# A change to a kernel

A Trainium2 kernel in Tile. Each change is traced through the code before it is run; then its result is given, and at the end why.

## The inputs

From the reference program:

~~~python
D_MODEL = 1024
BATCH = 1
SEQ = 2048
DEPTH = 1
HEAD_DIM = 64
ATT_WIDTH = D_MODEL // 2
N_ATT_HEADS = ATT_WIDTH // HEAD_DIM
DIL_PATTERNS = ((128, 1), (512, 4), (2048, 16))
POOL_WIDTH = D_MODEL - ATT_WIDTH
POOL_WINDOWS = (2, 4, 8, 16)
N_POOL_GROUPS = len(POOL_WINDOWS)
POOL_GROUP_DIM = POOL_WIDTH // N_POOL_GROUPS
IN_WIDTH = 3 * ATT_WIDTH + POOL_WIDTH
MIX_WIDTH = ATT_WIDTH + POOL_WIDTH
D_FF = ((8 * D_MODEL // 3 + 127) // 128) * 128
CONV_WIDTH = 3
PLE_DIM = 256
EPS = 1e-6
kernel_name = "hybrid_dilated_attn_multiscale_pool_block"
_drawn_inputs = setup_inputs
def setup_inputs(seed: int = 0) -> dict:
    key = jax.random.key(seed)
    ks = jax.random.split(key, 20)
    f32 = jnp.float32
    def nrm(k, shape, scale):
        return jax.random.normal(k, shape, f32) * scale
    return {
        "x": nrm(ks[0], (BATCH, SEQ, D_MODEL), 1.0),
        "p": nrm(ks[1], (DEPTH, BATCH, SEQ, PLE_DIM), 1.0),
        "ln_mix": 1.0 + nrm(ks[2], (DEPTH, D_MODEL), 0.02),
        "w_in": nrm(ks[3], (DEPTH, D_MODEL, IN_WIDTH), D_MODEL ** -0.5),
        "pool_w": nrm(ks[4], (DEPTH, N_POOL_GROUPS, POOL_GROUP_DIM, POOL_GROUP_DIM), POOL_GROUP_DIM ** -0.5),
        "pool_scale": 1.0 + nrm(ks[5], (DEPTH, POOL_WIDTH), 0.1),
        "w_out": nrm(ks[6], (DEPTH, MIX_WIDTH, D_MODEL), MIX_WIDTH ** -0.5),
        "ln_ffn": 1.0 + nrm(ks[7], (DEPTH, D_MODEL), 0.02),
        "w_up": nrm(ks[8], (DEPTH, D_MODEL, 2 * D_FF), D_MODEL ** -0.5),
        "conv_w": nrm(ks[9], (DEPTH, CONV_WIDTH, 2 * D_FF), CONV_WIDTH ** -0.5),
        "conv_b": nrm(ks[10], (DEPTH, 2 * D_FF), 0.02),
        "w_down": nrm(ks[11], (DEPTH, D_FF, D_MODEL), D_FF ** -0.5),
        "ln_ple": 1.0 + nrm(ks[12], (DEPTH, D_MODEL), 0.02),
        "w_ple_gate": nrm(ks[13], (DEPTH, D_MODEL, D_MODEL), D_MODEL ** -0.5),
        "w_ple": nrm(ks[14], (DEPTH, PLE_DIM, D_MODEL), PLE_DIM ** -0.5),
        "ln_final": 1.0 + nrm(ks[15], (D_MODEL,), 0.02),
    }
def setup_inputs(seed=0):
    import zlib
    import numpy as np
    out = dict(_drawn_inputs(seed))
    spreads = {}
    factors = {'ln_mix': 4.524, 'ln_ffn': 4.694, 'conv_b': 4.798, 'ln_ple': 8.0, 'ln_final': 2.861}
    for name, (base, spread) in spreads.items():
        noise = np.random.default_rng([zlib.crc32(name.encode()), seed]).standard_normal(out[name].shape)
        drawn = base * np.exp(spread * noise) if base else spread * noise
        out[name] = __import__('jax').numpy.asarray(drawn.astype(out[name].dtype))
    for name, factor in factors.items():
        out[name] = (out[name] * factor).astype(out[name].dtype)
    return out
~~~

## The kernel

This version passes the check below. Parts that the changes do not touch are left out, as marked.

~~~python
import itertools
import math
from contextlib import ExitStack
import concourse.bass as bass
import concourse.tile as tile
from concourse import mybir
from concourse.masks import make_identity
from concourse._compat import with_exitstack
F32 = mybir.dt.float32
F32R = mybir.dt.float32r
AF = mybir.ActivationFunctionType
ALU = mybir.AluOpType
PSUM = bass.MemoryType.PSUM
DRAM = bass.MemoryType.DRAM
P = 128
D = 1024
KD = D // P
S = 2048
H = 8
DH = 64
NPAIR = H // 2
FF = 2816
NF = FF // P
CH = 512
# ... lines 25 to 37 left out
CFG = {"tt": 2, "ee": 2, 'ord': [['B', 0], ['G', 0], ['M', 0], ['h', 2], ['N', 0], ['F', 0], ['nm', 0], ['p', 7], ['o', 8], ['ne', 0], ['V', 6], ['fm', 0], ['l', 2], ['W', 6], ['S', 1], ['fe', 0], ['T', 1]], 'perm': [3, 1, 2, 0], 'fp': [[0], [1], [2], [3]], 'np': [[0, -1], [1], [2], [3]], 'm': [9, 10, 13, 4, 6, 7]}
class Shared:
    pass
def fp(ap):
    return ap.bitcast(F32)
def rdma(nc, dst, src):
    nc.sync.dma_start(fp(dst) if dst.dtype == F32R else dst, fp(src) if src.dtype == F32R else src)
class Ticker:
    def __init__(self):
        self.todo = []
    def later(self, n, fn):
        self.todo.append([n, fn])
    def tick(self):
        due = []
        for e in self.todo:
            e[0] -= 1
            if e[0] <= 0:
                due.append(e)
        for e in due:
            self.todo.remove(e)
            e[1]()
    def flush(self):
        while self.todo:
            self.tick()
def split(nc, hi, lo, src, low=None):
    nc.scalar.copy(hi, src)
    (low or nc.gpsimd).tensor_tensor(lo, src, fp(hi), op=ALU.subtract)
def mm3(nc, ps, wh, wl, ah, al, first, last, again=False):
    nc.tensor.matmul(ps, wh, ah, start=first, stop=False, skip_group_check=again)
    nc.tensor.matmul(ps, wh, al, start=False, stop=False, skip_group_check=again)
    nc.tensor.matmul(ps, wl, ah, start=False, stop=last, skip_group_check=again)
# ... lines 69 to 109 left out
def add_square(nc, pool, acc, src, first, nsq=1, tile=None, eng=None):
# ... lines 111 to 113 left out
    else:
        sq = fp(tile("sq")) if tile else pool.tile([P, CH], F32, tag="sq", bufs=nsq, name="sq")
        if eng:
            eng.tensor_tensor(sq[:, :n], src, src, op=ALU.mult)
        else:
            nc.scalar.activation(sq[:, :n], src, AF.Square)
        nc.vector.tensor_tensor(acc[:, :n], acc[:, :n], sq[:, :n], op=ALU.add)
def normed(nc, g, hi, lo, src, inv, col, eng=None):
    gain = g.vec[:, col : col + 1]
    (eng or nc.vector).tensor_tensor(src, src, inv, op=ALU.mult)
    nc.scalar.activation(hi, src, AF.Copy, scale=gain)
    nc.vector.scalar_tensor_tensor(lo, src, gain, fp(hi), op0=ALU.mult, op1=ALU.subtract)
ACFG = dict(nk=3, sc=5, ml=[[1,3,5,11],[1,3,5,7]], pq=[], ph=[1,2,4,8], fi=1, mn=[1,2],ld=4, lu=2, la=3, a0=1, low=[[[1, 0], [1, 1], [1, 1], [0, 0]], [[0, 0]] * 4, [[0, 0]] * 4], man=("PE", "ACT", "DVE", "POOL"))
EN = dict(PE=mybir.EngineType.PE, ACT=mybir.EngineType.Activation, DVE=mybir.EngineType.DVE, POOL=mybir.EngineType.Pool)
def phase_project(tc, g, xT, w_in, pool_w, rcnt):
# ... lines 129 to 132 left out
    with ExitStack() as ctx:
        wres = ctx.enter_context(tc.tile_pool(name="a_w", bufs=1, reuse_waits="tile"))
        sb = ctx.enter_context(tc.tile_pool(name="a_sb", bufs=1, reuse_waits="tile"))
# ... lines 136 to 147 left out
        def fetch(c, grp, k):
            i = (grp * KD + k) % 3 if c == 0 and grp < 3 else 0
            tag, bufs = (("raw", 3), ("wuh", 3), ("wul", 3))[i]
            raw = sb.tile([P, 512], F32R if i else F32, tag=tag, bufs=bufs, name=f"wr{grp}_{k}")
            raw = fp(raw) if i else raw
            nc.sync.dma_start(raw, w_in[k * P : (k + 1) * P, grp * 512 : (grp + 1) * 512])
            return raw
        def load_w(pool, raw, grp, k, tag, bufs, low=None):
            hi = pool.tile([P, 512], F32R, tag=tag + "h", bufs=bufs, name=f"wh{grp}_{k}")
            lo = pool.tile([P, 512], F32R, tag=tag + "l", bufs=bufs, name=f"wl{grp}_{k}")
# ... lines 158 to 163 left out
        held = {}
        def loads(c):
# ... lines 166 to 169 left out
            for hf in range(2):
                xt = sb.tile([P, 4, CH], F32, tag="x", bufs=2, name=f"x{c}_{hf}")
                m = 2 if c == 0 else 4
                for a in range(0, 4, m):
                    ka = slice(4 * hf + a, 4 * hf + a + m)
# ... lines 175 to 187 left out
        def norm_a(st, k):
            xk = st.xs[k][:, : st.n]
            nc.vector.tensor_tensor(xk, xk, st.inv[:, : st.n], op=ALU.mult)
        def norm_b(st, k):
# ... lines 192 to 194 left out
            st.hn.append((hi[:, :n], lo[:, :n]))
            gain = g.vec[:, V_MIX + k : V_MIX + k + 1]
            nc.scalar.activation(hi[:, :n], st.xs[k][:, :n], AF.Copy, scale=gain)
            st.low = lambda: nc.vector.scalar_tensor_tensor(
                lo[:, :n], st.xs[k][:, :n], gain, fp(hi[:, :n]), op0=ALU.mult, op1=ALU.subtract
# ... lines 200 to 204 left out
        def fetch_to(i):
            while fetched[0] < len(wants) and wants[fetched[0]][0] <= i:
                _, c, grp, k = wants[fetched[0]]
# ... lines 208 to 210 left out
        def ahead(i):
            while done[0] < len(wants) and wants[done[0]][0] <= i:
# ... lines 213 to 217 left out
                raw = raws.pop((c, grp, k))
# ... lines 219 to 230 left out
        for c, (t0, n) in enumerate(chunks):
            cs = slice(t0, t0 + n)
            final = c == len(chunks) - 1
            nxt = None
            for gi, grp in enumerate((0, 1, 2, 3) if not final else (0, 1, 3, 2)):
                if gi == 2 and not final:
                    tk.later(2, lambda st=nxt: scale(st))
                    tk.later(5, lambda st=nxt: spread_(st))
                nt = 4 if grp != 2 else n // P
                ps = [psum.tile([P, CH], F32, tag="b1", name=f"z{c}_{grp}_{j}") for j in range(nt)]
                apart = final and grp == 2
                for k in range(KD if not apart else 0):
# ... lines 243 to 248 left out
                    ah, al = cur.hn[k]
                    for j in range(nt):
                        js = slice(j * P, (j + 1) * P)
                        if grp == 2:
                            mm3(nc, ps[j], ah[:, js], al[:, js], wh, wl, k == 0, k == KD - 1)
                        else:
                            mm3(nc, ps[j][:, :n], wh[:, js], wl[:, js], ah, al, k == 0, k == KD - 1)
                    tk.tick()
# ... lines 257 to 286 left out
                def by_inv():
                    if unscaled:
                        pu = ps[unscaled.pop(0)][:, :n]
                        nc.vector.tensor_tensor(pu, pu, inv, op=ALU.mult)
                by_inv()
                for j in range(nt):
                    if apart:
                        for k in range(KD):
                            js = slice(j * P, (j + 1) * P)
                            ah, al = cur.hn[k]
                            mm3(nc, ps[j], ah[:, js], al[:, js], *held[grp, k], k == 0, k == KD - 1)
                            if k % 4 == 3:
                                tk.tick()
# ... lines 300 to 302 left out
                    if grp == 0:
                        hi, lo = zpair("q", n)
                        nc.scalar.activation(hi, pj, AF.Copy, scale=QSCALE)
                        nc.vector.scalar_tensor_tensor(lo, pj, QSCALE, fp(hi), op0=ALU.mult, op1=ALU.subtract)
                        rdma(nc, g.qh[j][:, cs], hi)
                        rdma(nc, g.ql[j][:, cs], lo)
                    elif grp == 1:
                        hi, lo = (by_residue(z) for z in zpair("k", n))
                        nc.scalar.copy(hi, pr)
                        nc.vector.tensor_tensor(lo, pr, fp(hi), op=ALU.subtract)
                        rdma(nc, residues(g.kk[j][:, 0], t0, n), hi)
                        rdma(nc, residues(g.kk[j][:, 1], t0, n), lo)
                    elif grp == 2:
                        vt = sb.tile([P, H, 2, DH], F32R, tag="vt", bufs=NV, name="vt")
                        pv = ps[j].rearrange("p (h d) -> p h d", h=H)
                        if c == 0:
                            sc = cur.pw[:, j : j + 1]
                            nc.scalar.activation(vt[:, :, 0, :], pv, AF.Copy, scale=sc)
                            nc.vector.scalar_tensor_tensor(
                                vt[:, :, 1, :], pv, sc, fp(vt[:, :, 0, :]), op0=ALU.mult, op1=ALU.subtract
                            )
                        else:
                            nc.scalar.copy(vt[:, :, 0, :], pv)
                            nc.vector.tensor_tensor(vt[:, :, 1, :], pv, fp(vt[:, :, 0, :]), op=ALU.subtract)
                        for dst in (g.vn[t0 // P + j], g.vf[:, t0 // P + j]):
                            (nc.gpsimd if final else nc.sync).dma_start(
                                fp(dst.rearrange("r j h a d -> j r (h a d)")), fp(vt.rearrange("p h a d -> p (h a d)"))
# ... lines 330 to 339 left out
def pool_branch(nc, g, sb, psum, c, q, ps, t0, n, tail, rc, pw_h, pw_l, zpair, final):
    HALO = 15
    w = WINDOWS[q]
    cs = slice(t0, t0 + n)
# ... lines 344 to 351 left out
    def means():
        cur, first, have, i = u, 0, 1, 0
        while have < w:
# ... lines 355 to 357 left out
            eng.tensor_tensor(
                nxt[:, first : HALO + n], cur[:, first : HALO + n], cur[:, first - have : HALO + n - have], op=ALU.add
# ... lines 360 to 363 left out
        if c == 0:
            nc.vector.tensor_tensor(dl[:, :16], dl[:, :16], rc[:, q, :], op=ALU.mult)
            nc.vector.tensor_tensor(dl[:, :16], dl[:, :16], uu[:, :16], op=ALU.subtract)
            nc.vector.scalar_tensor_tensor(dl[:, 16:], dl[:, 16:], 1.0 / w, uu[:, 16:], op0=ALU.mult, op1=ALU.subtract)
        else:
            nc.vector.scalar_tensor_tensor(dl, dl, 1.0 / w, uu, op0=ALU.mult, op1=ALU.subtract)
        dh, dlo = zpair("d", n)
        nc.scalar.copy(dh, dl)
        def rest():
            nc.vector.tensor_tensor(dlo, dl, fp(dh), op=ALU.subtract)
            g.ticker.later(1 if final else ACFG["fi"], lambda: finish(dh, dlo))
        if final:
            rest()
        else:
            g.ticker.later(1, rest)
    def finish(dh, dlo):
        py = psum.tile([P, CH], F32, tag="py", name="py")[:, :n]
        mm3(nc, py, pw_h[:, q, :], pw_l[:, q, :], dh, dlo, True, True)
        sc = g.vec[:, V_PS + q : V_PS + q + 1]
        hi, lo = zpair("m", n)
        def emit():
            nc.scalar.activation(hi, py, AF.Copy, scale=sc)
            nc.vector.scalar_tensor_tensor(lo, py, sc, fp(hi), op0=ALU.mult, op1=ALU.subtract)
            nc.gpsimd.dma_start(fp(g.mh[4 + q][:, cs]), fp(hi))
            nc.gpsimd.dma_start(fp(g.ml[4 + q][:, cs]), fp(lo))
        g.ticker.later(1, emit)
    g.ticker.later(ACFG["ml"][1 if final else 0][q], means)
# ... lines 391 to 399 left out
def phase_attention(tc, g, mx, near_b, far_b):
# ... lines 401 to 403 left out
    with ExitStack() as ctx:
        sb = ctx.enter_context(tc.tile_pool(name="b_sb", bufs=1, reuse_waits="tile"))
        ps_n = ctx.enter_context(tc.tile_pool(name="b_n", bufs=1, space=PSUM, reuse_waits="tile"))
# ... lines 407 to 409 left out
        heads, steps, groups, pairs = {}, {}, {}, {}
        def load_qk(h):
            t = heads[h] = Shared()
            pr, e = h // 2, h % 2
            rows = slice(DH * e, DH * e + DH)
# ... lines 415 to 432 left out
        def load_v(pr, which, q):
            v = sb.tile([P, 4, 2, P], F32R, tag=which, bufs=4, name=f"{which}_{pr}_{q}")
# ... lines 435 to 438 left out
        def begin(s):
            h, n = divmod(s, NQ)
            if s % (2 * NQ) == 0:
                pt = pairs[h // 2] = Shared()
                pt.st1 = mx.tile([P, 2, 2, NQ], F32, tag="st1", bufs=2, name="st1")
                pt.st3 = mx.tile([P, 4, 2, 2, 4], F32, tag="st3", bufs=2, name="st3")
                pt.s1 = mx.tile([P, S], F32, tag="s1", bufs=2, name="s1")
                pt.s3 = mx.tile([P, 4, CH], F32, tag="s3", bufs=2, name="s3")
            st = steps[s] = Shared()
            st.n = n = n - n % 4 + CFG["perm"][n % 4]
            st.t, st.pt, st.e = heads[h], pairs[h // 2], h % 2
# ... lines 450 to 452 left out
            st.ns, st.fs = slice(256 - st.wn, 256), slice(256, 256 + st.wf)
            st.nm1, st.nm3 = st.pt.st1[:, 0, st.e, n : n + 1], st.pt.st3[:, st.r, 0, st.e, st.i : st.i + 1]
            st.d1, st.d3 = st.pt.st1[:, 1, st.e, n : n + 1], st.pt.st3[:, st.r, 1, st.e, st.i : st.i + 1]
            st.tt = sb.tile([P, 768], F32, tag="tt", bufs=CFG["tt"], name="tt")
            st.ee = sb.tile([P, 768], F32, tag="ee", bufs=CFG["ee"], name="ee")
        def far_scores(s):
# ... lines 459 to 462 left out
            cl = slice(st.i * P, (st.i + 1) * P)
            nc.tensor.matmul(st.fv, t.qr[:, st.r, cl], keys, start=True, stop=False)
            nc.tensor.matmul(st.fv, t.qlr[:, st.r, cl], keys, start=False, stop=True)
        def near_scores(s):
            st = steps[s]
            t, n = st.t, st.n
            if s == 0:
                near_bank.append(ps_n.tile([P, CH], F32, tag="n", name="sn"))
            st.nv = near_bank[0][:, (s % 2) * 256 : (s % 2) * 256 + st.wn]
            keys = tokens(t.ks, n) if st.nb == 1 else two_tiles(t.ks, n)
            qs = slice(n * P, (n + 1) * P)
            nc.tensor.matmul(st.nv, t.qhh[:, qs], keys, start=True, stop=False, skip_group_check=True)
            nc.tensor.matmul(st.nv, t.qll[:, qs], keys, start=False, stop=True, skip_group_check=True)
        def near_max(s):
            st = steps[s]
            nc.vector.tensor_tensor_reduce(
                st.tt[:, st.ns], st.nv, st.t.nb[:, 256 - st.wn :], 1.0, BIG, ALU.add, ALU.min, st.nm1
            )
        def far_max(s):
            st = steps[s]
            nc.vector.tensor_tensor_reduce(
                st.tt[:, st.fs], st.fv, st.t.fb[:, 512 - st.wf :], 1.0, BIG, ALU.add, ALU.min, st.nm3
# ... lines 485 to 491 left out
        def turn(s):
# ... lines 493 to 497 left out
            for b in range(2 - st.nb, 2 + st.nf):
                bs = slice(b * P, (b + 1) * P)
# ... lines 500 to 512 left out
        def low(s):
            st = steps.pop(s)
            nc.vector.tensor_tensor(st.dl, st.src, fp(st.dh), op=ALU.subtract)
        def near_pv(gi, kbs, first):
            gr, q0 = groups[gi], 4 * (gi % 4)
            for kb in kbs:
                if q0 + kb < 0:
                    continue
                m0, m1 = max(0, kb), min(3, kb + 1)
                b0, b1 = 4 * m0 + kb + 1, 4 * m1 + kb + 1
                kt = q0 + kb
                for pt in (gr.h, gr.l):
                    nc.tensor.matmul(
                        gr.o[1][:, m0 * P : (m1 + 1) * P],
                        vals[gi // 8, "v1", kt // 4][:, kt % 4, gi // 4 % 2, :],
                        pt[:, b0 : b1 + 1 : 4, :],
                        start=first,
                        stop=False,
                        skip_group_check=True,
                    )
                    first = False
        def far_pv(gi, kbs, first):
            gr = groups[gi]
            for kb in kbs:
                for pt in (gr.h, gr.l):
                    nc.tensor.matmul(
                        gr.o[0][:, kb * P :],
                        vals[gi // 8, "v3", gi % 4][:, kb, gi // 4 % 2, :],
                        pt[:, 6 * kb + 2 : 18 + kb : 5, :],
                        start=first,
                        stop=False,
# ... lines 544 to 550 stand in the diff
            mine = slice(DH * e, DH * e + DH)
            other = slice(DH * (1 - e), DH * (1 - e) + DH)
            return e, mine, other, pt.s1[:, q * CH : (q + 1) * CH] if near else pt.s3[:, q, :]
# ... lines 554 to 573 stand in the diff
            if part % 2 == 0:
                gr.__dict__.setdefault("o", []).append(ps_o.tile([P, CH], F32, tag="o", name="o"))
            if part < 2:
                far_pv(gi, CFG["fp"][2 * part], part == 0)
            else:
                near_pv(gi, CFG["np"][2 * part - 4], part == 2)
        def values_b(v):
            gi, part = v // 4, v % 4
            if part < 2:
                far_pv(gi, CFG["fp"][2 * part + 1], False)
            else:
                near_pv(gi, CFG["np"][2 * part - 3], False)
        def fold(v):
            gi, part = v // 4, v % 4
            if part == 1 and gi < LAST:
                copy_out(nc.scalar.copy, gi, False)
        def folded(v):
            gi, part = v // 4, v % 4
            if part % 2 and gi >= LAST:
                add_out(gi, part == 3)
            elif part == 3:
                copy_out(nc.vector.tensor_copy, gi, True)
            if part == 3:
                groups.pop(gi)
        def stats(s):
            if (s + 1) % (2 * NQ) == 0:
                pr = s // (2 * NQ)
                if pr < NPAIR - 1:
                    mix_stats(nc, g, mx, ps_t, pr, pairs[pr])
                else:
                    last_near(nc, g, mx, ps_t, pairs[pr])
        def mix(s):
            for pr in range(NPAIR - 1):
                d = s - (pr + 1) * 2 * NQ
                if d == 1:
                    mix_stats_store(nc, g, pr, pairs[pr])
                if d == 4:
                    mix_stats_load(nc, g, mx, pr, pairs[pr])
                if d == CFG["m"][0]:
                    mix_lift(nc, g, mx, pairs[pr])
# ... lines 614 to 625 stand in the diff
            nc.vector.tensor_copy(sel[:, c], g.ident[:8, c : 8 : NCH, None].to_broadcast([8, 2, DH]))
        with tc.manual_schedule(engines=set(EN.values())):
            for dst, src in load_qk(0):
                rdma(nc, dst, src)
            for q in range(4):
                for which in ("v3", "v1"):
                    rdma(nc, *load_v(0, which, q))
            queue = []
            stages = {
                "F": far_scores, "N": near_scores, "fm": far_max, "nm": near_max, "fe": far_exp, "ne": near_exp,
                "T": turn, "h": high, "l": low, "V": values, "W": values_b, "S": stats, "M": mix, "o": fold, "p": folded, "B": begin, "G": shifts
            }
            for s in range(NS + 10):
                if s < NS:
# ... lines 640 to 646 stand in the diff
                            rdma(nc, *load_v(pr, *V_STEPS[s - 2 * NQ * (pr - 1)]))
                if s == NS + 2:
                    last_far(nc, g, mx, ps_t, pairs[NPAIR - 1])
                    pieces = pairs[NPAIR - 1].pieces = last_weights(nc, mx, pairs[NPAIR - 1])
                for nm, lag in CFG["ord"]:
                    if 0 <= s - lag < NS or nm in "MG":
                        stages[nm](s - lag)
                for _ in range({NS + 3: 3, NS + 4: 2, NS + 5: 1}.get(s, 0)):
                    next(pieces)
    pairs[NPAIR - 1].sel = sel
    return pairs[NPAIR - 1]
def mix_stats(nc, g, sb, psum, pr, pt):
    tp = psum.tile([P, 1024], F32, tag="t", name="tps")
    nc.tensor.transpose(tp[:64, :P], pt.st1.rearrange("p a e n -> p (a e n)"), g.ident)
    far = tp[:16, CH:].rearrange("p (c r) -> p r c", r=4)
    for r in range(4):
        nc.tensor.transpose(far[:, r, :], pt.st3[:, r].rearrange("p a e i -> p (a e i)"), g.ident)
    sx = sb.tile([64, P], F32, tag="sx", name="sx")
    nc.vector.tensor_copy(sx, tp[:64, :P])
    sy = sb.tile([16, CH], F32, tag="sy", name="sy")
    nc.vector.tensor_copy(sy, tp[:16, CH:])
    pt.sx, pt.sy = sx, sy
def mix_stats_store(nc, g, pr, pt):
# ... lines 670 to 673 left out
    pt.sn = sb.tile([P, 2, 2, 16], F32, tag="sn", name="sn")
    pt.sf = sb.tile([P, 2, 2, 16], F32, tag="sf", name="sf")
# ... lines 676 to 683 left out
def last_near(nc, g, sb, psum, pt):
# ... lines 685 to 692 left out
    pt.near = [sb.tile([16, CH], F32, tag="sy", name="nr")[:8], sb.tile([P, CH], F32, tag="m3", bufs=1, name="nr")[:8]]
    for a in range(2):
        nc.vector.tensor_copy(pt.near[a], near[:8, a * CH : (a + 1) * CH])
def last_far(nc, g, sb, psum, pt):
# ... lines 697 to 701 left out
    pt.far = [sb.tile([8, CH], F32, tag="fr", bufs=2, name="fr") for _ in range(2)]
    for a in range(2):
        nc.scalar.copy(pt.far[a], far[:8, a * CH : (a + 1) * CH])
def last_weights(nc, sb, pt):
    both = (pt.near, pt.far)
    lo = sb.tile([P, CH], F32, tag="m1", bufs=1, name="lo")[:8]
    nc.vector.tensor_tensor(lo, pt.near[0], pt.far[0], op=ALU.min)
    yield
    for mx_, _ in both:
        nc.vector.tensor_tensor(mx_, lo, mx_, op=ALU.subtract)
    yield
    for ex, _ in both:
        nc.scalar.activation(ex, ex, AF.Exp)
    yield
    for ex, dn in both:
        nc.vector.tensor_tensor(dn, ex, dn, op=ALU.mult)
    yield
    nc.vector.tensor_tensor(lo, pt.near[1], pt.far[1], op=ALU.add)
    yield
    nc.vector.reciprocal(lo, lo)
    yield
    pt.w = []
    for ex, _ in both:
        hi, low = (sb.tile([P, CH], F32R, tag=f"wb{y}", bufs=2, name=f"w{y}")[:8] for y in range(2))
        nc.vector.tensor_tensor(ex, ex, lo, op=ALU.mult)
        nc.scalar.copy(hi, ex)
        nc.vector.tensor_tensor(low, ex, fp(hi), op=ALU.subtract)
        pt.w.append((hi, low))
    yield
def last_fetch(nc, ps, pt, c):
# ... lines 732 to 735 left out
    pt.__dict__.setdefault("wb", {})[c] = [ps[:, x * CH : (x + 1) * CH] for x in range(2)]
def mix_lift(nc, g, sb, pt):
    sn, st3 = pt.sn, pt.sf
    lo = sb.tile([P, 2, 16], F32, tag="lo", name="lo")
    nc.vector.tensor_tensor(lo, sn[:, 0], st3[:, 0], op=ALU.min)
    pt.wts = sb.tile([P, 2, 2, 16], F32, tag="wts", name="wts")
    ex = sb.tile([P, 2, 2, 16], F32, tag="ex", name="ex")
    nc.vector.tensor_tensor(ex[:, 0], lo, sn[:, 0], op=ALU.subtract)
    nc.vector.tensor_tensor(ex[:, 1], lo, st3[:, 0], op=ALU.subtract)
    nc.scalar.activation(pt.wts, ex, AF.Exp)
def mix_weights(nc, g, sb, pr, pt):
    sn, st3, wts = pt.sn, pt.sf, pt.wts
    dn = sb.tile([P, 2, 2, 16], F32, tag="dn", name="dn")
    nc.vector.tensor_tensor(dn[:, 0], wts[:, 0], sn[:, 1], op=ALU.mult)
    nc.vector.tensor_tensor(dn[:, 1], wts[:, 1], st3[:, 1], op=ALU.mult)
    nc.vector.tensor_tensor(dn[:, 0], dn[:, 0], dn[:, 1], op=ALU.add)
    rs = sb.tile([P, 2, 16], F32, tag="rs", name="rs")
    nc.vector.reciprocal(rs, dn[:, 0])
    nc.vector.tensor_tensor(wts, wts, rs[:, None, :, :].to_broadcast([P, 2, 2, 16]), op=ALU.mult)
    nc.gpsimd.dma_start(
        g.wd[pr].rearrange("ae (i r) -> i ae r", r=16), wts.rearrange("p a e r -> p (a e) r")
    )
def mix_fetch(nc, g, sb, q, pr, pt, c, bufs=2):
    cs = slice(c * CH, (c + 1) * CH)
    wb = []
    for a in range(2):
        w = sb.tile([P, CH], F32, tag=f"wb{a}", bufs=bufs, name=f"wb{a}")
        q.dma_start(w, g.wd[pr][2 * a : 2 * a + 2, None, cs].to_broadcast([2, DH, CH]))
        wb.append(w)
    pt.__dict__.setdefault("wb", {})[c] = wb
def mix_products(nc, g, sb, eng, pt, c):
    cs = slice(c * CH, (c + 1) * CH)
    wb = pt.wb.pop(c)
    m1 = sb.tile([P, CH], F32, tag="m1", bufs=1, name="m1")
    m3 = sb.tile([P, CH], F32, tag="m3", bufs=1, name="m3")
    eng.tensor_tensor(m1, pt.s1[:, cs], wb[0], op=ALU.mult)
    eng.tensor_tensor(
        m3.rearrange("p (i r) -> p i r", r=4),
        pt.s3.rearrange("p r i -> p i r")[:, c * P : c * P + P, :],
        wb[1].rearrange("p (i r) -> p i r", r=4),
        op=ALU.mult,
# ... lines 777 to 782 stand in the diff
def mix_store(nc, g, sb, eng, q, pr, pt, c):
    cs = slice(c * CH, (c + 1) * CH)
    hi = sb.tile([P, CH], F32R, tag="ah", bufs=3, name="ah")
    lo = sb.tile([P, CH], F32R, tag="al", bufs=3, name="al")
    mix_split(nc, eng, pt, hi, lo)
    def store():
        q.dma_start(fp(g.mh[pr][:, cs]), fp(hi))
        q.dma_start(fp(g.ml[pr][:, cs]), fp(lo))
    return store
def phase_rest(tc, g, mxs, mx, last_pair, xT, pT, w_out, w_up, w_down, w_gate, w_ple, outT):
    nc = tc.nc
    tk = g.ticker
    NW = 5
    with ExitStack() as ctx:
        sb = ctx.enter_context(tc.tile_pool(name="c_sb", bufs=1, reuse_waits="tile"))
        ps = Shared()
        def open_banks(i):
            st = ExitStack()
            ps.two = st.enter_context(tc.tile_pool(name=f"c_ps2{i}", bufs=2, space=PSUM, reuse_waits="tile"))
            ps.one = st.enter_context(tc.tile_pool(name=f"c_ps1{i}", bufs=4, space=PSUM, reuse_waits="tile"))
            return st
        def bank(name):
            return ps.one.tile([P, CH], F32, tag="b1", name=name)
# ... lines 806 to 830 left out
        cb = cctx.enter_context(tc.tile_pool(name="c_c", bufs=1, reuse_waits="tile"))
# ... lines 832 to 841 left out
        with tc.manual_schedule(engines={EN["DVE"], EN["ACT"]}):
            load_wo(ks[0])
            next(last_pair.pieces)
# ... lines 845 to 870 left out
        def sums_t(i, pool=None):
            if i < len(turns):
# ... lines 873 to 880 left out
                eng.tensor_tensor(t13[:, :CH], r0[:, CH:], r0[:, :CH], op=ALU.subtract)
                eng.tensor_tensor(t13[:, CH:], r1[:, :CH], r0[:, CH:], op=ALU.subtract)
                eng.tensor_tensor(r0[:, CH:], r1[:, :CH], t13[:, :CH], op=ALU.subtract)
        def sum_t4(i, pool=None):
            if i < len(turns):
# ... lines 886 to 888 left out
                ts[i].append(t4)
                if half:
                    nc.sync.dma_start(t4, g.td[f][:, 1024 + CH :])
                else:
                    nc.gpsimd.tensor_tensor(t4, r1[:, CH:], r0[:, CH:], op=ALU.subtract)
# ... lines 894 to 914 left out
        OPA, OPB = ("a11", "s2", "s1", "s4"), ("a12", "s3", "a22")
        A = {}
# ... lines 917 to 922 left out
        def split_operand(p, k, t):
            hi, lo = A[p][k]
            nc.scalar.copy(hi, t)
            (nc.gpsimd if k % 2 else nc.vector).tensor_tensor(lo, t, fp(hi), op=ALU.subtract)
        def prepare(half, pool, todo, nnt=6):
# ... lines 928 to 943 left out
            def step(k):
# ... lines 945 to 949 left out
                def norm(q):
# ... lines 951 to 953 left out
                    nc.vector.scalar_tensor_tensor(t[q], t[q], gain, inv[c], op0=ALU.mult, op1=ALU.mult)
                    if half and q == "a22":
                        emit(q, k, t[q])
                def sum_1():
# ... lines 958 to 960 left out
                    s1 = t["s1"] = t["a22"] if half else pool.tile([P, CH], F32, tag="nt", bufs=nnt, name="nt")
                    nc.vector.tensor_tensor(s1, t["a21"], t["a22"], op=ALU.add)
                    emit("s1", k, s1)
                def sum_3():
                    nc.vector.tensor_tensor(t["a21"], t["a11"], t["a21"], op=ALU.subtract)
                    emit("s3", k, t["a21"])
                def sum_2():
                    emit("a12", k, t["a12"])
                    nc.vector.tensor_tensor(t["a11"], t["s1"], t["a11"], op=ALU.subtract)
                    emit("s2", k, t["a11"])
                def sum_4():
                    nc.vector.tensor_tensor(t["a12"], t["a12"], t["a11"], op=ALU.subtract)
# ... lines 973 to 981 left out
        def hn_tiles(c, k):
            hi = hnp.tile([P, CH], F32R, tag="hnh", bufs=16, name=f"hnh{c}_{k}")
            lo = hnp.tile([P, CH], F32R, tag="hnl", bufs=16, name=f"hnl{c}_{k}")
            return hi, lo
        def mix_tiles(c, k):
            mh = cb.tile([P, CH], F32R, tag="m", bufs=16, name=f"mh{c}_{k}")
            ml = cb.tile([P, CH], F32R, tag="m", bufs=16, name=f"ml{c}_{k}")
            return mh, ml
        def load_mix(c, k):
            cs = slice(c * CH, (c + 1) * CH)
            mh, ml = mix_tiles(c, k)
            rdma(nc, mh, g.mh[k][:, cs])
            rdma(nc, ml, g.ml[k][:, cs])
            return mh, ml
        def out_norm(c, acc):
# ... lines 997 to 1000 left out
            tk.later(4, one)
        for c in range(NCH):
            cs = slice(c * CH, (c + 1) * CH)
# ... lines 1004 to 1008 left out
            def part(grp, kk):
                for k in kk:
                    for j in range(4):
                        js = slice((4 * grp + j) * P, (4 * grp + j + 1) * P)
                        mm3(nc, pss[grp][j], wo[k][0][:, js], wo[k][1][:, js], *mix[k], k == ks[0], k == ks[-1])
                    tk.tick()
                    if todo:
                        todo.pop(0)()
            def begin(grp):
                if grp == 0:
                    pss.append([bank(f"o{c}_{j}") for j in range(4)])
                else:
                    two = [bank2(f"o{c}_{4 + 2 * j}") for j in range(2)]
                    pss.append([two[j // 2][:, (j % 2) * CH : (j % 2 + 1) * CH] for j in range(4)])
                for j in range(4):
                    x = cb.tile([P, CH], F32, tag="xh1", bufs=10, name=f"xc{c}")
                    nc.sync.dma_start(x, xT[4 * grp + j, :, cs])
                    xs.append(x)
            squares = itertools.cycle((("sq", 1), ("dg", 2), ("dg", 2)))
            def square_tile(name):
                tag, bufs = next(squares)
                return cb.tile([P, CH], F32R, tag=tag, bufs=bufs, name=name)
            def end(grp):
                for j in range(4):
                    jj = 4 * grp + j
                    nc.vector.tensor_tensor(xs[jj], pss[grp][j], xs[jj], op=ALU.add)
                    nc.scalar.dma_start(g.h1[jj][:, cs], xs[jj])
                    add_square(nc, cb, acc, xs[jj], jj == 0, tile=square_tile)
                    hs.append(xs[jj])
            if c == 0:
                with tc.manual_schedule(engines={EN["DVE"], EN["ACT"]}):
                    def mixed(cc):
                        mix_products(nc, g, mx, nc.vector, last_pair, cc)
# ... lines 1042 to 1044 left out
                        else:
                            stores.append(mix_store(nc, g, mx, nc.vector, nc.sync, NPAIR - 1, last_pair, cc))
# ... lines 1047 to 1049 left out
                    for cc in range(2):
                        last_fetch(nc, bank2("wb"), last_pair, cc)
# ... lines 1052 to 1054 left out
                    last_fetch(nc, bank2("wb"), last_pair, 2)
# ... lines 1056 to 1058 left out
                    last_fetch(nc, bank2("wb"), last_pair, 3)
# ... lines 1060 to 1071 left out
                opa = octx.enter_context(tc.tile_pool(name="c_oa", bufs=1, side="right", reuse_waits="tile"))
# ... lines 1073 to 1097 left out
        while todo:
            todo.pop(0)()
# ... lines 1100 to 1108 left out
        def product(pst, p, i, w, first):
            wh, wl = W.pop((i, w))
            for k in range(HK):
                ksl = slice(k * P, (k + 1) * P)
                ah, al = A[p][k]
                for n, (x, y) in enumerate(((wh, ah), (wh, al), (wl, ah))):
# ... lines 1115 to 1117 left out
            tk.tick()
# ... lines 1119 to 1122 left out
        def conv_b(y, u, f, half):
            n = 1024
            nc.vector.scalar_tensor_tensor(y[:, 1:], u[:, : n - 1], coef(f, 1), y[:, 1:], op0=ALU.mult, op1=ALU.add)
            nc.vector.scalar_tensor_tensor(y[:, 2:], u[:, : n - 2], coef(f, 0), y[:, 2:], op0=ALU.mult, op1=ALU.add)
# ... lines 1127 to 1129 left out
            else:
                nc.vector.scalar_tensor_tensor(y[:, 0:1], hl[:, 1:2], coef(f, 1), y[:, 0:1], op0=ALU.mult, op1=ALU.add)
                nc.vector.scalar_tensor_tensor(y[:, 0:2], hl, coef(f, 0), y[:, 0:2], op0=ALU.mult, op1=ALU.add)
        def add(dst, pst):
            nc.vector.tensor_tensor(dst, dst, pst, op=ALU.add)
        FETCH = (("nt", 4), ("inv", 2))
        FETCH = [(t, n) for t, n in FETCH for _ in range(n)]
        class Refill:
# ... lines 1138 to 1140 left out
            def fetch(self):
                if self.n < len(self.todo):
# ... lines 1143 to 1145 left out
                    t = fp(t) if tag == "dg" else t
                    nc.sync.dma_start(t, g.op[self.half][p][k])
                    self.got.append(t)
                    self.n += 1
            def take(self, n=1):
                for _ in range(n):
# ... lines 1152 to 1160 left out
                    t = self.got.pop(0)
                    nc.scalar.copy(hi, t)
                    nc.vector.tensor_tensor(lo, t, fp(hi), op=ALU.subtract)
                    if m:
                        self.fetch()
        lo_, hi_ = slice(0, CH), slice(CH, 1024)
        units, dacts = {}, {}
        def first_units(n):
            raw = sb.tile([P, 1024], F32, tag="raw", bufs=2, name="rd")[:, :CH]
            nc.sync.dma_start(raw, w_down[n * P : (n + 1) * P, :CH])
            tag = ("a11", "s2", "s1")[n // 2]
            ra = opa.tile([P, CH], F32R, tag=tag, bufs=8, name="ra")
            nc.sync.dma_start(fp(ra), g.oq[0]["a11"][n])
            def rest():
                w = wtile()
                split(nc, w[:, :CH], w[:, CH:], raw, nc.vector)
                ah = opa.tile([P, CH], F32R, tag=tag, bufs=8, name="ah")
                al = opa.tile([P, CH], F32R, tag=tag, bufs=8, name="al")
                split(nc, ah, al, fp(ra), nc.vector)
                units[n] = (w[:, :CH], w[:, CH:]), (ah, al)
# ... lines 1181 to 1183 left out
        sums = []
        def results(pr):
# ... lines 1186 to 1192 left out
            x = fp(fb.tile([P, CH], F32R, tag="dg", bufs=2, name="x"))
            def sums_13():
                nc.vector.tensor_tensor(x, one[:, hi_], two[:, hi_], op=ALU.add)
                keep(half, "s1", q, x)
                nc.vector.tensor_tensor(one[:, hi_], one[:, lo_], one[:, hi_], op=ALU.subtract)
                keep(half, "s3", q, one[:, hi_])
            def sum_2():
                nc.vector.tensor_tensor(x, x, one[:, lo_], op=ALU.subtract)
                keep(half, "s2", q, x)
            def sum_4():
                nc.vector.tensor_tensor(two[:, lo_], two[:, lo_], x, op=ALU.subtract)
                keep(half, "s4", q, two[:, lo_])
            sums.extend([[0, sums_13], [2, sum_2], [4, sum_4]])
        first_f = [None]
        def due_sums():
            for e in sums[:]:
                e[0] -= 1
                if e[0] < 0:
                    sums.remove(e)
                    e[1]()
        def down_sums(q):
            b = []
            for r in (w_down[q * P : (q + 1) * P, :], w_down[(q + NP) * P : (q + NP + 1) * P, :]):
                for x in range(2):
                    t = fb.tile([P, CH], F32, tag="nt", bufs=4, name="nt")
                    nc.gpsimd.dma_start(t, r[:, x * CH : (x + 1) * CH])
                    b.append(t)
            def rest():
                b11, b12, b21, b22 = b
                for n, (o, x, y) in enumerate(((b11, b12, b11), (b12, b22, b12), (b22, b22, b11), (b21, b21, b22))):
                    nc.gpsimd.tensor_tensor(o, x, y, op=ALU.subtract)
                    nc.gpsimd.dma_start(g.dd[q][("t1", "t3", "t2", "t4")[n]], o)
            return rest
        with tc.manual_schedule(engines=set(EN.values())):
# ... lines 1227 to 1235 left out
            for i in range(len(turns) + 1):
# ... lines 1237 to 1259 left out
                def splits(slot):
                    if i == 0:
                        at = {4: (("b11", "t2"),), 5: (("t1", "t3"),), 6: (("b22", "b21"), ("t4",))}
                    else:
                        at = {2: (("b11", "t2"),), 4: (("t1", "t3"),), 6: (("b22", "b21"), ("t4",))}
# ... lines 1265 to 1353 left out
        psd = dctx.enter_context(tc.tile_pool(name="c_psd", bufs=1, space=PSUM, reuse_waits="tile"))
        fd = dctx.enter_context(tc.tile_pool(name="c_fd", bufs=1, reuse_waits="tile"))
# ... lines 1356 to 1372 left out
        def ahead(n):
            while nload[0] < min(n, len(order)):
# ... lines 1375 to 1382 left out
                ah = fd.tile([P, CH], F32R, tag="ah", bufs=7, name="ah")
                al = fd.tile([P, CH], F32R, tag="al", bufs=7, name="al")
# ... lines 1385 to 1397 left out
        for n, (half, x, q) in enumerate(order):
            pa, wb, chain, starts, (row, col) = SEQ[x]
            mine = "AB"[(half + (not chain)) % 2]
            def other(name, half=half):
                return psd.tile([P, CH], F32, tag="AB"[(half + 1) % 2], bufs=4, name=name)
            if q == 0:
# ... lines 1404 to 1408 left out
                if starts:
                    banks[mine] = [psd.tile([P, CH], F32, tag=mine, bufs=4, name="dn") for _ in range(4)]
# ... lines 1411 to 1456 left out
        db = ctx.enter_context(tc.tile_pool(name="c_d", bufs=1, reuse_waits="tile"))
# ... lines 1458 to 1482 left out
        for i, (t0, n, off, row) in enumerate(pieces):
            cs = slice(t0, t0 + n)
# ... lines 1485 to 1503 left out
            def close(j, gp, pl):
                o = j * n % CH
                if o == 0:
                    whole.append(db.tile([P, CH], F32, tag="h3", bufs=11, name="h3"))
# ... lines 1508 to 1566 left out
def tile_layer(ctx, tc, xT, pT, vec, w_in, pool_w, w_out, w_up, w_down, w_gate, w_ple, near_b, far_b, rcnt, outT, upto=9):
# ... lines 1568 to 1581 left out
    right = ctx.enter_context(tc.tile_pool(name="right", bufs=1, side="right"))
# ... lines 1583 to 1593 left out
    g.mh = per(KD, [P, S], F32R, "mh")
    g.ml = per(KD, [P, S], F32R, "ml")
# ... lines 1596 to 1605 left out
    with tc.manual_schedule(engines={mybir.EngineType.PE}):
        with tc.manual_schedule(engines={EN[e] for e in ACFG["man"]}):
            phase_project(tc, g, xT, w_in, pool_w, rcnt)
        if upto > 1:
            mxs = ExitStack()
            mx = mxs.enter_context(tc.tile_pool(name="b_mx", bufs=1, side="right", reuse_waits="tile"))
# ... lines 1612 to 1660 left out
def kernel(**inputs):
# ... lines 1662 to 1667 left out
    for name in _INS:
        a = laid[name]
        arrays[f"in_{name}_dram"] = a
        args.append(nc.dram_tensor(f"in_{name}_dram", a.shape, mybir.dt.from_np(a.dtype), kind="ExternalInput").ap())
# ... lines 1672 to 1676 left out
~~~

## The check

Each version is built for the chip and then run in the instruction-level simulator with its race detector on. The run must end, and the outputs must be finite and agree with the reference within bounds. A version can fail by a data race, a semaphore race, a deadlock, NaN or inf, wrong values, a read of memory that it has not written, or a refusal by the build. The simulator fills memory that was never written with NaN and refuses most reads of bytes that still belong to an earlier tile. Tile gives a tile its slot at its first write; tiles of one tag take their slots in the order in which the code first writes them, while other ready work may be reordered; a deadlock over slots is found when the kernel is built. The race detector takes semaphore waits and drains, with what follows from them, as order. Queue order serves between TensorE's matmuls and transposes, except in the row-tile case below; on another engine it does not order a compute instruction's write after an earlier compute instruction's read, whatever the distance. It also counts as data races, when nothing orders them, two engines on one PSUM bank and 32-partition quadrant, reads included; two matmuls from different row tiles of one tiling mode into one bank and quadrant; and two Pool instructions in which different Q7 cores both read or both write the same 16 partitions, the cores being counted from each operand's start partition. A wait on an engine's compute instruction covers its earlier compute instructions. Most reads of SBUF or PSUM bytes last written under another tensor's name are refused, padding included.

## Change 1, to the kernel above

~~~diff
--- before.py
+++ after.py
@@ -544,7 +544,7 @@
                         skip_group_check=True,
                     )
                     first = False
-        shift = []
+        sums = Ticker()
         def halves(pt, gi, near):
             h, q = divmod(gi, 4)
             e = h % 2
@@ -554,20 +554,18 @@
         def copy_out(copy, gi, near):
             e, mine, other, dst = halves(pairs[gi // 8], gi, near)
             o = groups[gi].o[near]
-            t = sb.tile([P, CH], F32, tag="ev", bufs=4, name="ev") if e else dst
+            t = sb.tile([P, CH], F32, tag="ev", bufs=5, name="ev")
             copy(t, o)
-            if e:
-                nc.sync.dma_start(dst[mine], t[mine])
-            shift.append(lambda: nc.gpsimd.dma_start(dst[mine], t[other], accum_op=ALU.add))
+            nc.sync.dma_start(dst[mine], t[other])
+            sums.later(3, lambda: nc.gpsimd.tensor_tensor(dst[mine], dst[mine], t[mine], op=ALU.add))
         def add_out(gi, near):
             e, mine, other, dst = halves(pairs[gi // 8], gi, near)
             o = groups[gi].o[near]
-            ev = sb.tile([P, CH], F32, tag="ev", bufs=4, name="ev")
+            ev = sb.tile([P, CH], F32, tag="ev", bufs=5, name="ev")
             nc.scalar.copy(ev[mine], o[other])
             nc.vector.tensor_tensor(dst[mine], o[mine], ev[mine], op=ALU.add)
         def shifts(s):
-            while shift:
-                shift.pop(0)()
+            sums.tick()
         def values(v):
             gi, part = v // 4, v % 4
             gr = groups[gi]
@@ -614,12 +612,15 @@
                 if d == CFG["m"][1]:
                     mix_weights(nc, g, mx, pr, pairs[pr])
                 for c in range(NCH):
-                    if d == CFG["m"][2] + CFG["m"][3] * c:
+                    quick = pr == NPAIR - 2
+                    at = d - (12 + 4 * c if quick else 13 + 7 * c)
+                    if at == 0:
                         mix_fetch(nc, g, mx, nc.gpsimd, pr, pairs[pr], c)
-                    if d == CFG["m"][2] + CFG["m"][3] * c + CFG["m"][4]:
-                        mix_products(nc, g, mx, nc.gpsimd, pairs[pr], c)
-                    if d == CFG["m"][2] + CFG["m"][3] * c + CFG["m"][5]:
-                        mix_store(nc, g, mx, nc.gpsimd, nc.gpsimd, pr, pairs[pr], c)()
+                    if at == 6:
+                        ops[pr, c] = mix_steps(nc, g, mx, pr, pairs[pr], c)
+                    for _ in range(1 + quick if (pr, c) in ops else 0):
+                        next(ops[pr, c], None)
+        ops = {}
         near_bank = []
         sel = mx.tile([8, NCH, 2, DH], F32R, tag="sel", name="sel")
         for c in range(NCH):
@@ -640,7 +641,7 @@
                     h, n = divmod(s, NQ)
                     if n == 1 and h + 1 < H:
                         queue += load_qk(h + 1)
-                    if queue:
+                    if queue and n % 2:
                         rdma(nc, *queue.pop(0))
                     for pr in range(1, NPAIR):
                         if s - 2 * NQ * (pr - 1) in V_STEPS:
@@ -777,6 +778,30 @@
     )
     eng.tensor_tensor(m1, m1, m3, op=ALU.add)
     pt.m1 = m1
+def mix_steps(nc, g, sb, pr, pt, c):
+    cs = slice(c * CH, (c + 1) * CH)
+    wb = pt.wb.pop(c)
+    m1 = sb.tile([P, CH], F32, tag="m1", bufs=1, name="m1")
+    m3 = sb.tile([P, CH], F32, tag="m3", bufs=1, name="m3")
+    nc.gpsimd.tensor_tensor(m1, pt.s1[:, cs], wb[0], op=ALU.mult)
+    yield
+    nc.gpsimd.tensor_tensor(
+        m3.rearrange("p (i r) -> p i r", r=4),
+        pt.s3.rearrange("p r i -> p i r")[:, c * P : c * P + P, :],
+        wb[1].rearrange("p (i r) -> p i r", r=4),
+        op=ALU.mult,
+    )
+    yield
+    nc.gpsimd.tensor_tensor(m1, m1, m3, op=ALU.add)
+    yield
+    hi = sb.tile([P, CH], F32R, tag="ah", bufs=3, name="ah")
+    lo = sb.tile([P, CH], F32R, tag="al", bufs=3, name="al")
+    nc.gpsimd.tensor_copy(hi, m1)
+    nc.gpsimd.dma_start(fp(g.mh[pr][:, cs]), fp(hi))
+    yield
+    nc.gpsimd.tensor_tensor(lo, m1, fp(hi), op=ALU.subtract)
+    nc.gpsimd.dma_start(fp(g.ml[pr][:, cs]), fp(lo))
+    yield
 def mix_split(nc, eng, pt, hi, lo):
     eng.tensor_copy(hi, pt.m1)
     eng.tensor_tensor(lo, pt.m1, fp(hi), op=ALU.subtract)
~~~

### Trace

1. The diff, hunk by hunk.
 - `shift = []` becomes `sums = Ticker()`.
 - `copy_out` always takes an "ev" tile (bufs 4 to 5), sends `t[other]` to `dst[mine]` on the SP queue, and three ticks later runs a Pool `tensor_tensor` on `dst[mine]` and `t[mine]`. The accumulating DMA goes away. `add_out` changes only its bufs, and `shifts` ticks once.
 - `mix` gets new times and a generator per (pr, c), kept in `ops`.
 - `queue` is popped only at odd n.
 - `mix_steps` is new: tags m1, m3, ah, al, all on Pool, with DMAs to `g.mh` and `g.ml`.

2. Values in `copy_out`. Before, `dst[mine]` was o[mine] + o[other] for both e=0 and e=1. Now the DMA places o[other] there and the Pool add brings in o[mine]. The DMA moves across partitions, while the add has all three operands starting at 0 (e=0) or at 64 (e=1). The sum is the same. `dst[other]` is no longer written for e=0, but the odd head fills that half itself. Every later read of s1 or s3 takes both halves after both heads, so nothing unwritten is read.

3. Does the last add fire before its readers? "G" runs at every s through `nm in "MG"`. Far copies are registered at s=4gi+9 and near copies at 4gi+10, both after G in that step, so the adds fire at 4gi+12 and 4gi+13. For the last group of pair pr, gi=8pr+7, giving s=32pr+41, which is d=9. The first mix read is at d=19 (quick: 18). If LAST is 31, gi=30 registers by s=130 and fires at 133, inside the loop that ends at 137. This closes.

4. Can the "ev" slots deadlock? Allocations come at s=9, 10, 13, 14 and so on, and the adds at 12, 13, 16, 17. G runs before "o", so at s=13 both older tiles have had their adds issued. Two tiles are live against five slots, plus the short use in `add_out`. There is no cycle. One more slot costs 2 KiB per partition; the pool's other sizes are left out, so no total can be formed.

5. Are s1 and s3 (bufs=2) reused too early? Pair pr+2 first writes s3 at s=32(pr+2)+9, which is d=41 of pair pr, and s1 at d=42. Non-quick c=3 is fetched at d=34, reads s1 at d=40 and reads s3 at d=41. "M" stands before "o" in `CFG["ord"]`, so the s3 read is traced first and the new write waits for it. It is tight, and it closes.

6. Generators. Non-quick takes one step per s: c=0 runs d=19..23, c=1 26..30, c=2 33..37, c=3 40..44. Five yields need five nexts, and later nexts return the default. Quick takes two per step: c=3 starts at d=30 (s=126), with both products there, the sum and hi at 127, and lo at 128. `last_near` takes tag m3 in stage "S" of s=128, after M and after the last m3 read at 127. `last_weights` first writes m1 at s=131. Tags wb0 and wb1 have two slots: in quick, c+2 is fetched at +8 while both reads are at +6; in the other, +14 against +6 and +7. The fetch at d=12 follows `mix_weights` at d=10, and `g.wd` is a tracked DRAM tile. This closes.

7. Does the half-rate queue starve a head? `load_qk(h+1)` enters at n=1, and pops come at n=1,3,...,15, eight per head. The next head starts at n=0 of the following one. The length of the `load_qk` list is in left-out lines, so more than eight entries cannot be excluded or shown.

8. Operand legality. Pool reads only SBUF here (dst, t, s1, s3, m1, m3, wb, hi). The PSUM bank `o` is still read by ACT or DVE in `copy`. The copy to a F32R hi was already done on Pool by the old store. Closed.

9. Neighbours on Pool. With e=1, the add works on partitions 64 to 127. Counted from each operand's start partition, core 0 takes 64..79, core 1 takes 80..95, core 2 96..111 and core 3 112..127. A full 128-partition instruction of `mix_steps` gives 64..79 to core 4 and so on. Is an odd-head add ever beside a mix step without a wait between them?
 - Odd head 3 is gi=12..15. Its adds fire at s=60, 61, 64, 65, 68, 69, 72 and 73.
 - Pair 0 (base 32) has c=1 steps at s=58..62, c=2 at 65..69, c=3 at 72..76.
 - At s=60, G issues the far add on `dst[64:128]`, then M issues `nc.gpsimd.tensor_tensor(m1, m1, m3, op=ALU.add)` over 128 partitions.

10. Waits between those two. The s=60 add needs the DMA into `dst[mine]` and the ACT copy of t, neither produced by a mix step. The m1+m3 sum needs m1 and m3, written by Pool at s=58 and s=59. A wait on the s=59 instruction covers earlier ones, not the add issued after it. They share no bytes, so no data dependency orders them. The Trainium skill's GPSIMD reference says consecutive Pool instructions are no barrier between Q7 cores: each core starts the next instruction once its own share is done. Core 0 may still be on partitions 64..79 for the add while core 4 reads the same partitions for m1+m3, and both also write there. The check counts different cores both reading or both writing the same 16 partitions as a race, same bytes or not.

11. Is it one lucky pair? At s=61 the near add follows the m1+m3 of s=60 with no Pool operand in common, then the hi copy waits only on that sum. At s=72 an add stands before the first m1 product of c=3, which reads s1 and wb0. Several such pairs exist. The even-head adds start at 0 and agree with the full instructions' cores. The old version had no half-partition Pool compute here: the addition was an accumulating DMA.

12. Weighing. Values, slot reuse, generator timing and the m1/m3 handover close by count. The queue length stays open. The printed lines show unordered Pool pairs on partitions 64..127 with different cores, on every schedule because Pool is manually ordered. The forecast is a data race, with some doubt whether unseen builder waits order such pairs.

Verdict before the run: it fails with a data race (chance of passing: 39 in 100).

### Result

The version passed the check. It also gave the right result on a Trainium2 chip.

## Why change 1 passed

A near version deadlocked:

~~~text
DeadlockException: Deadlock detected!
Tile m3_7688 (needed by I-7698, InstTensorTensor from kernel.py::787) is waiting for a slot of tag 'm3' (without tag= or offset=, a tile's tag is its name) of pool 'b_mx' (bufs=1); all of that tag's slots are held by nr_7658.
Tile lo_7703 (needed by I-7704, InstTensorTensor from kernel.py::708) is waiting for a slot of tag 'm1' of pool 'b_mx' (bufs=1); all of that tag's slots are held by m1_7687.
If the tiles on a line above must be live at the same time, raise bufs= for their tag or give some of them another tag.
  line 1697, in kernel: with tile.TileContext(nc) as tc:
~~~

From that version to this one:

~~~diff
--- before.py
+++ after.py
@@ -613,10 +613,11 @@
                     mix_weights(nc, g, mx, pr, pairs[pr])
                 for c in range(NCH):
-                    at = d - 13 - (7 if pr < NPAIR - 2 else 5) * c
+                    quick = pr == NPAIR - 2
+                    at = d - (12 + 4 * c if quick else 13 + 7 * c)
                     if at == 0:
                         mix_fetch(nc, g, mx, nc.gpsimd, pr, pairs[pr], c)
                     if at == 6:
                         ops[pr, c] = mix_steps(nc, g, mx, pr, pairs[pr], c)
-                    if (pr, c) in ops:
+                    for _ in range(1 + quick if (pr, c) in ops else 0):
                         next(ops[pr, c], None)
         ops = {}
~~~

The place most easily broken is the handover of tags "m1" and "m3", both `bufs=1`, from `mix_steps` of pair 2 to `last_near` and `last_weights`. With `12 + 4 * c` and two `next` calls per trip, c=3 starts at d=30, s=126. Both products are issued there, the sum and `hi` at 127, `lo` at 128. "M" stands before "S" in `CFG["ord"]`. So m3's last reader is issued before `last_near` takes its "m3" tile `nr` at s=128, and m1's before `last_weights` writes its `lo` at s=131.

The near version used `13 + 5 * c` and one step per trip. There c=3 started at d=34: m1 was written at s=130 and m3 wanted at 131, when `nr_7658` already held the slot. That tile is released only after `pt.near[1]` is read, behind `lo`. `lo_7703` waits for `m1_7687`, whose last readers follow m3's product. That is the cycle of the message, which names the tiles.

In the passing version the odd-head Pool adds stand beside full-width mix steps. The checker reported no race. A wait that Tile generates is the likely reason, but no printed line shows it. For these inputs the chip run agrees.

The trace in hindsight. Step 10 went wrong. From "They share no bytes, so no data dependency orders them" it concluded that nothing orders them. The core count and the s=60 pair of step 9 are right, and the hazard is real on trn2. What was assumed is that Tile sets semaphores only where bytes overlap. The printed lines write no wait themselves. Tile generates the semaphores, so printed dataflow alone could not show that a wait was missing. Step 12 then turned this into "unordered" pairs "on every schedule", although manual scheduling fixes the order of issue and says nothing about waits. Steps 10 to 12 should have left the point open, as step 12's last clause half does.

Step 6 had the deciding place with the right numbers: s=126, 127, 128 and 131. Steps 3 to 5 recount correctly too. Step 7 rightly left the queue length open.

To carry over. When work on single-buffered tags is spread over loop trips, compare the trip of each tile's last read with the trip in which another function first writes that tag. For Pool instructions on shifted partitions under Tile, missing byte overlap does not by itself show that a wait is missing.
